# Rework of the GLA/SWA layer kernel: on-chip transposes moved from the tensor engine to SP-queue DMA, the previous-half state prologue reordered, and the last down-projection and layer norm rescheduled

A Trainium2 kernel in raw Bass for eight cores, reviewed for correctness before it was run.

## The reference

~~~python
import math
import jax, jax.numpy as jnp
from jax import lax
import numpy as np
D_MODEL = 2048
BATCH = 4
SEQ = 4096
DEPTH = 1
D_MIX = D_MODEL
D_GLA = D_MIX // 2
D_SWA = D_MIX - D_GLA
GLA_HEADS = 4
GLA_DK = D_GLA // 2 // GLA_HEADS
GLA_DV = D_GLA // GLA_HEADS
GLA_KW = GLA_HEADS * GLA_DK
GATE_RANK = 16
GATE_TAU = 16.0
GLA_CHUNK = 64
SWA_HEAD_DIM = 64
SWA_Q_HEADS = D_SWA // SWA_HEAD_DIM
SWA_KV_HEADS = 2
SWA_GROUP = SWA_Q_HEADS // SWA_KV_HEADS
SWA_KVW = SWA_KV_HEADS * SWA_HEAD_DIM
WINDOW = 128
D_FF = 4 * D_MODEL
SPLITS = (GLA_KW, GLA_KW, D_GLA, D_GLA, GATE_RANK, D_SWA, SWA_KVW, SWA_KVW)
D_IN = sum(SPLITS)
ALPHA = (2 * DEPTH) ** 0.25
BETA = (8 * DEPTH) ** -0.25
LN_EPS = 1e-5
RMS_EPS = 1e-5
kernel_name = "hybrid_gla_swa_sink_deepnorm"
def split_points():
    pts, acc = [], 0
    for s in SPLITS[:-1]:
        acc += s
        pts.append(acc)
    return pts
def layer_norm(x, g, b):
    xf = x.astype(jnp.float32)
    mu = jnp.mean(xf, axis=-1, keepdims=True)
    var = jnp.mean(jnp.square(xf - mu), axis=-1, keepdims=True)
    y = (xf - mu) * lax.rsqrt(var + LN_EPS) * g.astype(jnp.float32) + b.astype(jnp.float32)
    return y.astype(x.dtype)
def gla_mixer(q, k, v, gk, g_out, norm_w):
    B, S, H, dk = q.shape
    dv = v.shape[-1]
    C = GLA_CHUNK
    nc = S // C
    def to_chunks(t):
        return t.astype(jnp.float32).reshape(B, nc, C, H, t.shape[-1]).transpose(1, 0, 3, 2, 4)
    qc = to_chunks(q) * (dk ** -0.5)
    kc, vc, gc = to_chunks(k), to_chunks(v), to_chunks(gk)
    bc = jnp.cumsum(gc, axis=3)
    causal = jnp.tril(jnp.ones((C, C), dtype=bool))
    def step(state, inp):
        qb, kb, vb, bb = inp
        o_inter = jnp.einsum('bhcd,bhde->bhce', qb * jnp.exp(bb), state)
        diff = bb[:, :, :, None, :] - bb[:, :, None, :, :]
        decay = jnp.exp(jnp.where(causal[:, :, None], diff, -jnp.inf))
        attn = jnp.einsum('bhijd,bhjd->bhij', qb[:, :, :, None, :] * decay, kb)
        o_intra = jnp.einsum('bhij,bhje->bhie', attn, vb)
        b_last = bb[:, :, -1:, :]
        k_dec = kb * jnp.exp(b_last - bb)
        new_state = state * jnp.exp(b_last[:, :, 0, :, None]) + jnp.einsum('bhcd,bhce->bhde', k_dec, vb)
        return new_state, o_inter + o_intra
    state0 = jnp.zeros((B, H, dk, dv), jnp.float32)
    _, oc = lax.scan(step, state0, (qc, kc, vc, bc))
    o = oc.transpose(1, 0, 3, 2, 4).reshape(B, S, H, dv)
    o = o * lax.rsqrt(jnp.mean(jnp.square(o), axis=-1, keepdims=True) + RMS_EPS)
    o = o * norm_w.astype(jnp.float32) * jax.nn.silu(g_out.astype(jnp.float32))
    return o.reshape(B, S, H * dv).astype(q.dtype)
def swa_mixer(q, k, v, sinks):
    B, S, _, dh = q.shape
    W = WINDOW
    nb = S // W
    qb = q.astype(jnp.float32).reshape(B, nb, W, SWA_KV_HEADS, SWA_GROUP, dh)
    def band(t):
        tb = t.astype(jnp.float32).reshape(B, nb, W, SWA_KV_HEADS, dh)
        prev = jnp.concatenate([jnp.zeros_like(tb[:, :1]), tb[:, :-1]], axis=1)
        return jnp.concatenate([prev, tb], axis=2)
    kb, vb = band(k), band(v)
    s = jnp.einsum('bnqhgd,bnkhd->bnhgqk', qb, kb) * (dh ** -0.5)
    qi = jnp.arange(W)[:, None]
    kj = jnp.arange(2 * W)[None, :]
    in_window = (kj > qi) & (kj <= qi + W)
    blk = jnp.arange(nb)[:, None, None]
    valid = in_window[None] & ((blk > 0) | (kj[None] >= W))
    s = jnp.where(valid[None, :, None, None], s, -jnp.inf)
    sink = sinks.astype(jnp.float32).reshape(SWA_KV_HEADS, SWA_GROUP)[None, None, :, :, None, None]
    m = jnp.maximum(jnp.max(s, axis=-1, keepdims=True), sink)
    p = jnp.exp(s - m)
    denom = jnp.sum(p, axis=-1, keepdims=True) + jnp.exp(sink - m)
    o = jnp.einsum('bnhgqk,bnkhd->bnqhgd', p / denom, vb)
    return o.reshape(B, S, SWA_Q_HEADS * dh).astype(q.dtype)
def setup_inputs(seed: int = 0) -> dict:
    key = jax.random.key(seed)
    ks = jax.random.split(key, 12)
    f32 = jnp.float32
    x = jax.random.normal(ks[0], (BATCH, SEQ, D_MODEL), f32)
    col_scale = np.concatenate([np.full((s,), BETA if i in (2, 6, 7) else 1.0, np.float32)
                                for i, s in enumerate(SPLITS)])
    w_in = jax.random.normal(ks[1], (DEPTH, D_MODEL, D_IN), f32) * (D_MODEL ** -0.5) * jnp.asarray(col_scale)
    w_gk2 = jax.random.normal(ks[2], (DEPTH, GATE_RANK, GLA_KW), f32) * (GATE_RANK ** -0.5)
    b_gk = 0.1 * jax.random.normal(ks[3], (DEPTH, GLA_KW), f32)
    gla_norm_w = 1.0 + 0.02 * jax.random.normal(ks[4], (DEPTH, GLA_DV), f32)
    swa_sinks = 0.5 * jax.random.normal(ks[5], (DEPTH, SWA_Q_HEADS), f32)
    w_out = jax.random.normal(ks[6], (DEPTH, D_MIX, D_MODEL), f32) * (D_MIX ** -0.5) * BETA
    ln1_g = 1.0 + 0.02 * jax.random.normal(ks[7], (DEPTH, D_MODEL), f32)
    ln1_b = 0.02 * jax.random.normal(ks[8], (DEPTH, D_MODEL), f32)
    w_up = jax.random.normal(ks[9], (DEPTH, D_MODEL, D_FF), f32) * (D_MODEL ** -0.5)
    w_down = jax.random.normal(ks[10], (DEPTH, D_FF, D_MODEL), f32) * (D_FF ** -0.5) * BETA
    k2 = jax.random.split(ks[11], 2)
    ln2_g = 1.0 + 0.02 * jax.random.normal(k2[0], (DEPTH, D_MODEL), f32)
    ln2_b = 0.02 * jax.random.normal(k2[1], (DEPTH, D_MODEL), f32)
    return {"x": x, "w_in": w_in, "w_gk2": w_gk2, "b_gk": b_gk, "gla_norm_w": gla_norm_w,
            "swa_sinks": swa_sinks, "w_out": w_out, "ln1_g": ln1_g, "ln1_b": ln1_b,
            "w_up": w_up, "w_down": w_down, "ln2_g": ln2_g, "ln2_b": ln2_b}
def reference(x, w_in, w_gk2, b_gk, gla_norm_w, swa_sinks, w_out, ln1_g, ln1_b,
              w_up, w_down, ln2_g, ln2_b):
    B, S, _ = x.shape
    pts = split_points()
    for l in range(DEPTH):
        proj = jnp.einsum('bsd,de->bse', x, w_in[l])
        q_g, k_g, v_g, g_g, gk_lo, q_s, k_s, v_s = jnp.split(proj, pts, axis=-1)
        gk = jax.nn.log_sigmoid((jnp.einsum('bsr,rk->bsk', gk_lo, w_gk2[l]) + b_gk[l]).astype(jnp.float32)) / GATE_TAU
        gla_out = gla_mixer(q_g.reshape(B, S, GLA_HEADS, GLA_DK),
                            k_g.reshape(B, S, GLA_HEADS, GLA_DK),
                            v_g.reshape(B, S, GLA_HEADS, GLA_DV),
                            gk.reshape(B, S, GLA_HEADS, GLA_DK),
                            g_g.reshape(B, S, GLA_HEADS, GLA_DV),
                            gla_norm_w[l])
        swa_out = swa_mixer(q_s.reshape(B, S, SWA_Q_HEADS, SWA_HEAD_DIM),
                            k_s.reshape(B, S, SWA_KV_HEADS, SWA_HEAD_DIM),
                            v_s.reshape(B, S, SWA_KV_HEADS, SWA_HEAD_DIM),
                            swa_sinks[l])
        mix = jnp.einsum('bse,ed->bsd', jnp.concatenate([gla_out, swa_out], axis=-1), w_out[l])
        x = layer_norm(ALPHA * x + mix, ln1_g[l], ln1_b[l])
        hdn = jnp.square(jax.nn.relu(jnp.einsum('bsd,df->bsf', x, w_up[l])))
        ff = jnp.einsum('bsf,fd->bsd', hdn, w_down[l])
        x = layer_norm(ALPHA * x + ff, ln2_g[l], ln2_b[l])
    return x
~~~

## The kernel before

This version passed the check below.

Parts that the change does not touch are left out, as marked.

~~~python
import contextlib
import numpy as np
import concourse.bass as bass
import concourse.mybir as mybir
from concourse.bass_utils import run_bass_kernel_spmd
F32 = mybir.dt.float32
BF16 = mybir.dt.bfloat16
AF = mybir.ActivationFunctionType
ALU = mybir.AluOpType
D = 2048
NTOK = 2048
NT = 1024
DFF = 8192
ALPHA = 2.0 ** 0.25
LN_EPS = 1e-5
RMS_EPS = 1e-5
RING = 16384
ENGS = ["pe", "act", "dve", "pool", "sp"]
class Tile:
    __slots__ = ("name", "w", "r")
    def __init__(self, name):
        self.name = name
        self.w = None
        self.r = {}
class Op:
    __slots__ = ("eng", "idx", "fn", "waits", "signal", "stream", "sval")
GRAIN = {"xreg0": 256, "xreg1": 256, "small": 4, "bnst": 96, "negcC": 32, "eC": 32}
class Prog:
# ... lines 29 to 40 left out
    def pieces(self, ap):
# ... lines 42 to 68 left out
        return got
    def add(self, eng, fn, reads=(), writes=(), stream=None):
        op = Op()
        op.eng = eng
# ... lines 73 to 103 left out
        waits = []
        wd = self.waited[eng]
        for key, (val, d) in best.items():
            if val <= wd.get(key, -1):
                continue
            wd[key] = val
            waits.append(d)
            if d.stream is None:
                d.signal = True
# ... lines 113 to 121 left out
    def emit(self, block, sems_eng, sems_stream):
# ... lines 123 to 128 left out
        def run(h, e):
            for op in self.ops[e]:
# ... lines 131 to 134 left out
                if op.stream is not None:
                    ins.then_inc(sems_stream[op.stream], 16)
                elif op.signal:
                    ins.then_inc(sems_eng[e], 1)
# ... lines 139 to 146 left out
def advance(g):
# ... lines 148 to 150 left out
    except StopIteration:
        return False
def drive(main, *lights):
    debt = [0.0 for _ in lights]
    while advance(main):
# ... lines 156 to 161 left out
def build_program():
    nc = bass.Bass("TRN2", target_bir_lowering=False)
    def din(name, shape):
        return nc.dram_tensor(name, shape, F32, kind="ExternalInput").ap()
# ... lines 166 to 182 left out
    y = nc.dram_tensor("y", [NTOK, D], F32, kind="ExternalOutput").ap()
    es = contextlib.ExitStack()
    with es:
        def sb(name, shape, dtype):
            return es.enter_context(nc.sbuf_tensor(name, shape, dtype))
        WR = sb("wring", [128, RING], BF16)
        XR = [sb(f"xreg{i}", [128, 16384], BF16) for i in range(2)]
        RA = sb("racc", [128, 32768], BF16)
        EX = sb("rext", [128, 8192], BF16)
        EY = sb("rexu", [128, 4096], BF16)
# ... lines 193 to 209 left out
        ps = [es.enter_context(nc.psum_tensor(f"ps{i}", [128, 512], F32)) for i in range(8)]
        sems_eng = {e: es.enter_context(nc.semaphore(f"sem_{e}")) for e in ENGS}
# ... lines 212 to 218 left out
        qtT = [RA[:, 22528 + i * 1024: 22528 + (i + 1) * 1024] for i in range(2)]
        kd_tok = [RA[:, 24576 + i * 1024: 24576 + (i + 1) * 1024].rearrange("p (t d) -> p t d", d=128) for i in range(2)]
        v_tok = [r.rearrange("p (t e) -> p t e", e=256) for r in (RA[:, 26624:28672], EY[:, 2048:4096])]
        gw = f32v(RA, 28672, 2048).rearrange("p (t e) -> p t e", e=256)
        PT = [EX[:, i * 512:(i + 1) * 512] for i in range(8)]
        swtmp = [f32v(EX, 4096 + i * 1024, 512) for i in range(2)]
        kdT = [EX[:, 6144 + i * 512: 6144 + (i + 1) * 512] for i in range(2)]
        At4 = [EX[:, 7168 + i * 512: 7168 + (i + 1) * 512] for i in range(2)]
        gla_h = [EY[:, 1024 + i * 256:1280 + i * 256] for i in range(4)]
        gkloT = EY[:, 0:1024]
        vsT_h = [tmpr_t[:, i, 0:256].bitcast(BF16) for i in range(2)]
        junk = tmpr_t[:, 0, 0:128].bitcast(BF16)
        tmpr = [tmpr_t[:, i, :] for i in range(2)]
        x1b = [EY[:, i * 2048:(i + 1) * 2048] for i in range(2)]
        x_tok = RA[:, 12288:20480].rearrange("p (t e) -> p t e", e=2048)
        kd_all = [RA[:, 20480 + i * 2048:22528 + i * 2048].rearrange("p (t e) -> p t e", e=512) for i in range(2)]
        kd_tmp = [EY[:, 1024 + i * 512:1536 + i * 512] for i in range(4)]
        wg_prev = EY[:, 3072:3584].rearrange("p (k n) -> p k n", n=32)
        wkv_prev = EX[:, 0:4096].rearrange("p (k n) -> p k n", n=256)
        m_part = [f32v(r, o, 4096).rearrange("p (k e) -> p k e", e=512) for r, o in ((RA, 24576), (EX, 0))]
        m_all = XR[1][:, 0:8192].rearrange("p (k e) -> p k e", e=512)
        wv_prev = [XR[1][:, 8192 + i * 4096:12288 + i * 4096].rearrange("p (k n) -> p k n", n=256) for i in range(2)]
        gbc = f32v(EX, 0, 2048)
        bbc = f32v(EX, 4096, 2048)
        XV = [XR[i][:, :].rearrange("p (k t) -> p k t", k=16) for i in range(2)]
        acc = [f32v(RA, t * 4096, 2048) for t in range(8)]
        def record(P, wplan):
            T = P.t
            wlog = []
            bank_ctr = [0]
            def next_bank():
# ... lines 250 to 253 left out
            def next_small(n=1):
                if n > 1 and small_ctr[0] % n:
                    small_ctr[0] += n - small_ctr[0] % n
                i = small_ctr[0] % 64
                small_ctr[0] += n
                return small[:, i:i + n]
            def mm(out, lhsT, rhs, start, stop):
                P.add("pe", lambda h: h.matmul(out, lhsT=lhsT, rhs=rhs, start=start, stop=stop), [lhsT, rhs], [out])
            def tr(out, in_):
                P.add("pe", lambda h: h.transpose(out, in_, ident_b[:]), [in_, ident_b[:]], [out])
            def act(out, in_, func, bias=None, scale=None, accum_out=None):
                kw = {}
                rd = [in_]
# ... lines 267 to 278 left out
                P.add("act", lambda h: h.activation(out, in_, func, **kw), rd, wr)
            def tt(out, in0, in1, op):
                P.add("dve", lambda h: h.tensor_tensor(out, in0, in1, op), [in0, in1], [out])
            def ts(out, in0, s1, s2, op0, op1):
                rd = [in0] + [s for s in (s1, s2) if s is not None and not isinstance(s, float)]
                P.add("dve", lambda h: h.tensor_scalar(out, in0, s1, s2, op0, op1), rd, [out])
            def stt(out, in0, scalar, in1, op0, op1):
                rd = [in0, in1] + ([] if isinstance(scalar, float) else [scalar])
                P.add("dve", lambda h: h.scalar_tensor_tensor(out, in0, scalar, in1, op0, op1), rd, [out])
            def cp(eng, out, in_):
                if eng == "act":
                    P.add("act", lambda h: h.copy(out, in_), [in_], [out])
                else:
                    P.add(eng, lambda h: h.tensor_copy(out, in_), [in_], [out])
            def memset(out, v):
                P.add("dve", lambda h: h.memset(out, v), [], [out])
            def dma(q, stream, out, in_, reads, writes):
                P.add(q, lambda h: h.dma_start(out=out, in_=in_), reads, writes, stream=stream)
            walloc = []
# ... lines 298 to 309 left out
            def w_view(lo, nk, ncols):
                return WR[:, lo:lo + nk * ncols].rearrange("p (k n) -> p k n", n=ncols)
            def issue_w():
                while wissued[0] < min(len(wplan), wcap[0]):
                    j = wissued[0]
# ... lines 315 to 321 left out
            def load_w(src_ap, nk, ncols):
                i = len(wlog)
                wlog.append((src_ap, nk, ncols))
                if wplan is None:
                    return i, w_view(0, nk, ncols)
                issue_w()
                assert wissued[0] > i
                return i, w_view(alloc_w(i)[0], nk, ncols)
            def release_w(i):
                if wplan is not None:
                    wrel.add(i)
                    issue_w()
            xq = []
            def queue_half(src, pi, half, reg, dest):
                for kg in range(4):
                    out = XV[reg][:, kg * 4:(kg + 1) * 4, dest * 512:(dest + 1) * 512]
                    piece = src[pi * 8 + half * 4 + kg].rearrange("p (k t) -> p k t", k=4)
                    xq.append((f"x{half * 4 + kg}", out, piece))
            def issue_x(n):
                for _ in range(min(n, len(xq))):
                    s, out, in_ = xq.pop(0)
                    dma("pool", s, out, in_, [], [out])
            def load_piece(stream, out, in_):
                dma("pool", stream, out, in_.rearrange("p (k n) -> p k n", n=out.shape[2]), [], [out])
            dma("pool", "c1", ident_b[:], ident_in, [], [ident_b[:]])
            queue_half(xT_prev, 1, 1, 1, 1)
            issue_x(4)
            dma("pool", "c0", wgk2_b[:], w_gk2, [], [wgk2_b[:]])
            load_piece("c7", wg_prev, w_kv[:, 4096:4608])
            dma("sp", "c2", negb[:], b_gk, [], [negb[:]])
            dma("sp", "c3", pat_f[:], scanpat, [], [pat_f[:]])
            dma("sp", "c4", normw_bc[:], normw.partition_broadcast(128), [], [normw_bc[:]])
            dma("sp", "c5", sinkexp[:], sinks, [], [sinkexp[:]])
            memset(ones_b[:], 1.0)
            ts(negb[:], negb[:], -1.0, None, ALU.mult, ALU.bypass)
            late = []
            def ks_copies(bk, c0, n):
                for g in range(2):
                    for d in range(2):
                        cp("dve" if g else "act", ksT[d * 64:(d + 1) * 64, g, c0:c0 + n], bk[g * 64:(g + 1) * 64, 0:n])
            def prev_state():
                wks = [load_w(w_gla[h * 3][:, 0:2048], 16, 128) for h in range(4)]
                load_piece("c8", wkv_prev, w_kv[:, 0:4096])
                queue_half(xT_prev, 1, 0, 1, 0)
                queue_half(xT_prev, 0, 1, 0, 0)
                queue_half(xT_prev, 0, 0, 0, 1)
                issue_x(12)
                dma("pool", "c6", masks_b[:].rearrange("p a b -> p (a b)"), masks, [], [masks_b[:]])
                wcap[0] = 6
                blocks = [XV[1][:, :, 512:1024], XV[1][:, :, 0:512], XV[0][:, :, 0:512], XV[0][:, :, 512:1024]]
                def x_rows(b, kg2):
                    for tq in range(4):
                        bkb = next_bank()[:, :].bitcast(BF16)
                        for j in range(8):
                            tr(bkb[:, j * 128:(j + 1) * 128], blocks[b][:, kg2 * 8 + j, tq * 128:(tq + 1) * 128])
                        cp("act" if tq % 2 else "dve", x_tok[:, tq, kg2 * 1024:(kg2 + 1) * 1024], bkb)
                def gates(b):
                    bk = next_bank()
                    for j in range(4):
                        for i in range(4):
                            mm(bk[32 * i:32 * (i + 1), :], wg_prev[:, 4 * i + j, :], blocks[b][:, 4 * i + j, :], j == 0, j == 3)
                    cp("act", gkloT[:, 0:512], bk[:, :])
                def decays(b):
                    s0 = (1 - b % 2) * 4
                    hs = slice(s0 * 128, s0 * 128 + 512)
                    for h in range(4):
                        bk = next_bank()
                        mm(bk[:, :], wgk2_b[:, h * 128:(h + 1) * 128], gkloT[:, 0:512], True, True)
                        tf = tmpf[h]
                        act(tf, bk[:, :], AF.Exp, bias=negb[:, h:h + 1], scale=-1.0)
                        act(tf, tf, AF.Ln, bias=1.0)
                        P.add("dve", lambda hh, o=c_f[:, h, hs], d0=pat_f[:, :], d1=tf:
                              hh.tensor_tensor_scan(o, d0, d1, 0.0, ALU.mult, ALU.add), [pat_f[:, :], tf],
                              [c_f[:, h, hs]])
                    ts(negcC[:, :, s0:s0 + 4], c_f.rearrange("p h (c t) -> p h c t", t=128)[:, :, s0:s0 + 4, 127],
                       -1.0 / 16.0, None, ALU.mult, ALU.bypass)
                    for j in range(s0 + 3, s0 - 1, -1):
                        if b > 0 or j < 7:
                            tt(negcC[:, :, j], negcC[:, :, j], negcC[:, :, (j + 1) % 8], ALU.add)
                def keys(b):
                    s0 = (1 - b % 2) * 4
                    def rows(h):
                        bkb = next_bank()[:, :].bitcast(BF16)
                        for j in range(4):
                            tr(bkb[:, j * 128:(j + 1) * 128], kd_tmp[h][:, j * 128:(j + 1) * 128])
                        cp("dve" if h % 2 else "act", kd_all[b % 2][:, :, h * 128:(h + 1) * 128],
                           bkb[:, 0:512].rearrange("p (t d) -> p t d", t=4))
                    for h in range(4):
                        bk = next_bank()
                        for kc in range(16):
                            mm(bk[:, :], wks[h][1][:, kc, :], blocks[b][:, kc, :], kc == 0, kc == 15)
                        tf = tmpf[h]
                        for j in range(4):
                            act(tf[:, j * 128:(j + 1) * 128], c_f[:, h, (s0 + j) * 128:(s0 + j + 1) * 128], AF.Exp,
                                bias=negcC[:, h, s0 + j:s0 + j + 1], scale=1.0 / 16.0)
                        tt(kd_tmp[h], bk[:, :], tf, ALU.mult)
                        if h:
                            rows(h - 1)
                    return rows
                def sums(b, dcs):
                    for dc in dcs:
                        bk = next_bank()
                        for t in range(4):
                            mm(bk[:, :], x_tok[:, t, dc * 128:(dc + 1) * 128], kd_all[b % 2][:, t, :], t == 0, t == 3)
                        mp = m_part[dc // 8][:, dc % 8, :]
                        if b == 0:
                            cp("act" if dc % 2 else "dve", mp, bk[:, :])
                        else:
                            tt(m_all[:, dc, :] if b == 3 else mp, mp, bk[:, :], ALU.add)
                x_rows(0, 0)
                gates(0)
                x_rows(0, 1)
                decays(0)
                rows = keys(0)
                bk = next_bank()
                for kc in range(16):
                    mm(bk[:, 0:128], wkv_prev[:, kc, 0:128], blocks[0][:, kc, 384:512], kc == 0, kc == 15)
                ks_copies(bk, 0, 128)
                rows(3)
                bk = next_bank()
                for kc in range(16):
                    mm(bk[:, 0:128], blocks[0][:, kc, 384:512], wkv_prev[:, kc, 128:256], kc == 0, kc == 15)
                cp("act", vs[:, 0, :], bk[:, 0:128])
                for b in range(4):
                    sums(b, range(0, 8))
                    if b < 3:
                        x_rows(b + 1, 0)
                        gates(b + 1)
                    sums(b, range(8, 16))
                    if b < 3:
                        decays(b + 1)
                        x_rows(b + 1, 1)
                        keys(b + 1)(3)
                    if b == 0:
                        for h in range(2):
                            load_piece(f"wo{h}", wv_prev[h], w_gla[h * 3 + 1])
                    if b == 1:
                        queue_half(xT_own, 0, 0, 0, 0)
                        issue_x(4)
                    if b == 2:
                        wcap[0] = 1 << 30
                        for wi, _ in wks:
                            release_w(wi)
                        queue_half(xT_own, 0, 1, 0, 1)
                        issue_x(4)
                wvs = [(None, wv_prev[0]), (None, wv_prev[1])] + [load_w(w_gla[h * 3 + 1], 16, 256) for h in (2, 3)]
                for h in range(4):
                    bk = next_bank()
                    for kc in range(16):
                        mm(bk[:, 0:256], m_all[:, kc, h * 128:(h + 1) * 128], wvs[h][1][:, kc, :], kc == 0, kc == 15)
                    cp("dve", S_f[:, h, :], bk[:, 0:256])
                    cp("act", S_b[:, h, :], S_f[:, h, :])
                    if h >= 2:
                        release_w(wvs[h][0])
            def do_pass(p):
                pi = p % 2
                first_own = p == 2
                tok0 = pi * NT
                xT = XV[p % 2]
                mixT = XV[(p + 1) % 2]
                def proj_fm(wv, c0, m, half, bk):
                    for kc in range(16):
                        mm(bk[0:m, :], wv[:, kc, c0:c0 + m], xT[:, kc, half * 512:(half + 1) * 512], kc == 0, kc == 15)
                def proj_tm(wv, c0, n, t, out_ap):
                    for kc in range(16):
                        mm(out_ap, xT[:, kc, t * 128:(t + 1) * 128], wv[:, kc, c0:c0 + n], kc == 0, kc == 15)
# ... lines 488 to 494 left out
                def decay_unit(half):
                    hs = slice(half * 512, (half + 1) * 512)
                    for h in range(4):
# ... lines 498 to 500 left out
                        act(tf, bk[:, :], AF.Exp, bias=negb[:, h:h + 1], scale=-1.0)
                        act(tf, tf, AF.Ln, bias=1.0)
                        P.add("dve", lambda hh, o=c_f[:, h, hs], d0=pat_f[:, :], d1=tf:
                              hh.tensor_tensor_scan(o, d0, d1, 0.0, ALU.mult, ALU.add), [pat_f[:, :], tf],
                              [c_f[:, h, hs]])
                def misc():
                    w1i, wall = load_w(w_kv, 1, 4608)
                    w1 = wall[:, 0, 0:4096].rearrange("p (k n) -> p k n", n=256)
                    wg1 = wall[:, 0, 4096:4608].rearrange("p (k n) -> p k n", n=32)
                    issue_x(8)
                    for half in range(2):
                        bv = next_bank()
                        proj_fm(w1, 128, 128, half, bv)
                        cp("act", vsT_h[half], bv[:, :])
                        yield
                        bk = next_bank()
                        proj_fm(w1, 0, 128, half, bk)
                        ks_copies(bk, 128 + half * 512, 512)
                        yield
                        bkb = next_bank()[:, :].bitcast(BF16)
                        for j in range(4):
                            tr(bkb[:, j * 128:(j + 1) * 128], vsT_h[half][:, j * 128:(j + 1) * 128])
                        cp("act", vs[:, 1 + half * 4: 5 + half * 4, :], bkb[:, 0:512].rearrange("p (t e) -> p t e", t=4))
                    for half in range(2):
                        gk_unit(wg1, half)
                        yield
                    for half in range(2):
                        decay_unit(half)
                        yield
                    release_w(w1i)
                    ts(negcC[:].rearrange("p h c -> p (h c)"),
                       c_f.rearrange("p h (c t) -> p (h c) t", t=128)[:, :, 127], -1.0 / 16.0, None, ALU.mult, ALU.bypass)
                    act(eC[:].rearrange("p h c -> p (h c)"), negcC[:].rearrange("p h c -> p (h c)"), AF.Exp)
                def gla_proj(h):
                    hb = h % 2
                    def kd_transposes(half):
                        bkb = next_bank()[:, :].bitcast(BF16)
                        for j in range(4):
                            tr(bkb[:, j * 128:(j + 1) * 128], kdT[half][:, j * 128:(j + 1) * 128])
                        cp("act", kd_tok[hb][:, half * 4:(half + 1) * 4, :], bkb[:, 0:512].rearrange("p (t d) -> p t d", t=4))
                    ki, wkq = load_w(w_gla[h * 3], 32, 128)
                    wk, wq = wkq[:, 0:16], wkq[:, 16:32]
                    def k_step(half):
                        bk = next_bank()
                        proj_fm(wk, 0, 128, half, bk)
                        tf = tmpf[half]
                        act(tf, c_f[:, h, half * 512:(half + 1) * 512], AF.Exp, scale=1.0 / 16.0)
                        tt(ktT[hb][:, half * 512:(half + 1) * 512], bk[:, :], tf, ALU.mult)
                        tf = tmpf[2 + half]
                        for j in range(4):
                            cj = half * 4 + j
                            act(tf[:, j * 128:(j + 1) * 128], c_f[:, h, cj * 128:(cj + 1) * 128], AF.Exp,
                                bias=negcC[:, h, cj:cj + 1], scale=1.0 / 16.0)
                        tt(kdT[half], bk[:, :], tf, ALU.mult)
                    def v_step(tq):
                        bk = next_bank()
                        for j in range(2):
                            proj_tm(wv, 0, 256, tq * 2 + j, bk[:, j * 256:(j + 1) * 256])
                        cp("dve" if tq % 2 else "act", v_tok[hb][:, tq * 2:tq * 2 + 2, :], bk[:, :].rearrange("p (t e) -> p t e", t=2))
                    k_step(0)
                    yield
                    k_step(1)
                    kd_transposes(0)
                    yield
                    for half in range(2):
                        bk = next_bank()
                        proj_fm(wq, 0, 128, half, bk)
                        tf = tmpf[half]
                        act(tf, c_f[:, h, half * 512:(half + 1) * 512], AF.Exp, scale=-1.0 / 16.0)
                        stt(qtT[hb][:, half * 512:(half + 1) * 512], bk[:, :], 128.0 ** -0.5, tf, ALU.mult, ALU.mult)
                        if half == 0:
                            kd_transposes(1)
                        else:
                            release_w(ki)
                        yield
                    vi, wv = load_w(w_gla[h * 3 + 1], 16, 256)
                    for tq in range(4):
                        v_step(tq)
                        if tq == 3:
                            release_w(vi)
                        yield
                    gi, wg = load_w(w_gla[h * 3 + 2], 16, 256)
                    for tq in range(4):
                        bk = next_bank()
                        for j in range(2):
                            proj_tm(wg, 0, 256, tq * 2 + j, bk[:, j * 256:(j + 1) * 256])
                        tf = tmpf[2 + tq % 2]
                        act(tf, bk[:, :], AF.Exp, scale=-1.0)
# ... lines 589 to 596 left out
                def gla_chunks(h):
                    hb = h % 2
                    def chunk(t):
                        half = t // 4
                        bo = next_bank()
                        mm(bo[:, 0:256], At4[half][:, (t % 4) * 128:(t % 4 + 1) * 128], v_tok[hb][:, t, :], True, False)
                        mm(bo[:, 0:256], qtT[hb][:, t * 128:(t + 1) * 128], S_b[:, h, :], False, True)
                        bu = next_bank()
                        mm(bu[:, 0:256], kd_tok[hb][:, t, :], v_tok[hb][:, t, :], True, True)
                        stt(S_f[:, h, :], S_f[:, h, :], eC[:, h, t:t + 1], bu[:, 0:256], ALU.mult, ALU.add)
                        ss = next_small()
                        act(junk, bo[:, 0:256], AF.Square, accum_out=ss)
                        cp("act", S_b[:, h, :], S_f[:, h, :])
                        ln_ = next_small()
                        act(ln_, ss, AF.Ln, bias=RMS_EPS, scale=1.0 / 256.0)
                        rs = next_small()
                        act(rs, ln_, AF.Exp, scale=-0.5)
                        stt(gla_h[t % 4], bo[:, 0:256], rs, gw[:, t, :], ALU.mult, ALU.mult)
                    def tpose(t):
                        bkb = next_bank()[:, :].bitcast(BF16)
                        for ec in range(2):
                            tr(bkb[:, ec * 128:(ec + 1) * 128], gla_h[t % 4][:, ec * 128:(ec + 1) * 128])
                        cp("act" if t % 2 else "dve", mixT[:, 2 * h:2 * h + 2, t * 128:(t + 1) * 128],
                           bkb[:, 0:256].rearrange("p (e t) -> p e t", e=2))
                    for half in range(2):
                        bk = next_bank()
                        for j in range(4):
                            t = half * 4 + j
                            mm(bk[:, j * 128:(j + 1) * 128], ktT[hb][:, t * 128:(t + 1) * 128],
                               qtT[hb][:, t * 128:(t + 1) * 128], True, True)
                        tt(At4[half].rearrange("p (c t) -> p c t", c=4), bk[:, :].rearrange("p (c t) -> p c t", c=4),
                           masks_b[:, 0, :].unsqueeze(1).to_broadcast([128, 4, 128]), ALU.mult)
                    yield
                    for t in range(10):
                        if t > 1:
                            tpose(t - 2)
                        if t < 8:
                            chunk(t)
                        yield
                def swa_proj(g):
                    wq2 = [load_w(w_qs[g * 2 + pr], 16, 256) for pr in range(2)]
                    for half in range(2):
                        for c in range(4):
                            bk = next_bank()
                            proj_fm(wq2[c // 2][1], (c % 2) * 128, 128, half, bk)
                            cp("dve" if c % 2 else "act", qsT[g][:, c, half * 512:(half + 1) * 512], bk[:, :])
                            if half == 1 and c % 2:
                                release_w(wq2[c // 2][0])
                            yield
                def swa_blocks(g):
# ... lines 647 to 698 left out
                drive(gla_proj(0), (b0, 0.75))
                drive(gla_proj(1), (b0, 0.4), (g0, 1.0))
                drive(g0)
                drive(gla_proj(2), (b0, 0.3), (g1, 1.0))
                drive(g1)
                drive(b0)
                drive(gla_proj(3), (g2, 1.0))
                drive(g2)
                for t in range(4):
                    load_res(t)
                qs1 = swa_proj(1)
                for i in range(8):
                    advance(qs1)
                    advance(g3)
                    if i in (2, 4, 6):
                        advance(g3)
                    if i >= 4:
                        advance(b1)
                        advance(b1)
                drive(qs1)
                drive(g3)
                wo = {}
                wov = {}
                for q in range(4):
                    for kh in range(2):
                        if q < 2:
                            wo[q, kh], wov[q, kh] = load_w(w_out[q * 2 + kh], 8, 512)
                        else:
                            lo = (q - 2) * 8192 + kh * 4096
                            out = XR[p % 2][:, lo:lo + 4096].rearrange("p (k n) -> p k n", n=512)
                            dma("pool", f"wo{q * 2 + kh}", out, w_out[q * 2 + kh].rearrange("p (k n) -> p k n", n=512), [], [out])
                            wov[q, kh] = out
                def op_unit(q, t):
# ... lines 732 to 736 left out
                    P.add("dve", lambda hh, o=bnst[:, t, q, :], i=zq: hh.bn_stats(o, i), [zq], [bnst[:, t, q, :]])
                def stats(t):
                    mv = next_small(2)
                    st = bnst[:, t].rearrange("p a b -> p (a b)")
# ... lines 741 to 745 left out
                    return mv[:, 0:1], rs
                def centre(t, mu):
                    stt(acc[t], acc[t], mu, gbc, ALU.subtract, ALU.mult)
                def rescale(t, rs):
                    stt(acc[t], acc[t], rs, bbc, ALU.mult, ALU.add)
                def load_affine(i):
# ... lines 752 to 765 left out
                def end_tile(t):
                    mu, rs = stats(t)
                    def last():
                        rescale(t, rs)
                        act(x1b[t % 2], acc[t], AF.Copy)
                        due1.append((unit[0] + 2, t))
                    ops1.append(lambda: centre(t, mu))
                    ops1.append(last)
                def end_unit():
                    if due1 and due1[0][0] <= unit[0]:
                        to_x1T(due1.pop(0)[1])
                    if ops1:
                        ops1.pop(0)()
                    unit[0] += 1
                def ln2(t):
                    mu, rs = stats(t)
                    yield
                    centre(t, mu)
                    yield
                    rescale(t, rs)
                    dma("sp", f"y{t}", y[tok0 + t * 128: tok0 + (t + 1) * 128, :], acc[t], [acc[t]], [])
                    yield
                lns = []
                def late_step():
                    while lns and not advance(lns[0]):
                        lns.pop(0)
                for q in range(4):
# ... lines 793 to 818 left out
                hdn = XV[p % 2]
                def up_unit(wv, fcl, fc, half):
                    bk = next_bank()
                    for kc in range(16):
# ... lines 823 to 828 left out
                for s in range(4):
# ... lines 830 to 850 left out
                    if s == 3 and pi == 0:
                        for half in range(2):
                            queue_half(xT_own, 1, half, (p + 1) % 2, half)
                    def down_unit(q, t, wd):
                        bk = next_bank()
                        for fc in range(16):
                            mm(bk[:, :], hdn[:, fc, t * 128:(t + 1) * 128], wd[fc // 8][1][:, fc % 8, :], fc == 0, fc == 15)
                        zq = acc[t][:, q * 512:(q + 1) * 512]
                        if s == 0:
                            stt(zq, zq, ALPHA, bk[:, :], ALU.mult, ALU.add)
                        else:
                            tt(zq, zq, bk[:, :], ALU.add)
                        if s == 3:
                            P.add("dve", lambda hh, o=bnst[:, t, q, :], i=zq: hh.bn_stats(o, i), [zq], [bnst[:, t, q, :]])
                    def down_w(q):
                        return [load_w(w_down[s * 8 + q * 2 + fh], 8, 512) for fh in range(2)]
                    rows = s == 3 and pi == 1
                    for q in range(2 if rows else 4):
                        wd = down_w(q)
                        issue_x(2)
                        for t in range(8):
                            down_unit(q, t, wd)
                            if s == 3 and q == 3:
                                g = ln2(t)
                                advance(g)
                                lns.append(g)
                                if t % 3:
                                    late_step()
                        release_w(wd[0][0])
                        release_w(wd[1][0])
                    if rows:
                        wds = [down_w(q) for q in (2, 3)]
                        for t in range(8):
                            for i in range(2):
                                down_unit(2 + i, t, wds[i])
                            drive(ln2(t))
                        for wd in wds:
                            release_w(wd[0][0])
                            release_w(wd[1][0])
                late.extend(lns)
            prev_state()
            for p in (2, 3):
                do_pass(p)
            P.add("sp", lambda h: h.nop(), [T("stream", f"y{t}") for t in range(8)], [])
            return wlog
        plan = record(Prog(), None)
        P = Prog()
        record(P, plan)
        for s in P.streams:
            sems_stream[s] = es.enter_context(nc.semaphore(f"sem_{s}"))
        block = es.enter_context(nc.Block())
        P.emit(block, sems_eng, sems_stream)
    return nc
def host_layout(x, w_in, w_gk2, b_gk, gla_norm_w, swa_sinks, w_out, ln1_g, ln1_b, w_up, w_down, ln2_g, ln2_b):
    f = np.float32
    w = np.asarray(w_in[0], f)
# ... lines 907 to 953 left out
    in_maps = []
    def pieces(rows):
        return np.ascontiguousarray(rows.reshape(4, 512, 4, 4, 128).transpose(0, 2, 4, 3, 1).reshape(16, 128, 2048))
    for c in range(8):
# ... lines 958 to 967 left out
_NC_CACHE = {}
def kernel(x, w_in, w_gk2, b_gk, gla_norm_w, swa_sinks, w_out, ln1_g, ln1_b, w_up, w_down, ln2_g, ln2_b):
    in_maps = host_layout(x, w_in, w_gk2, b_gk, gla_norm_w, swa_sinks, w_out, ln1_g, ln1_b, w_up, w_down, ln2_g, ln2_b)
    if "nc" not in _NC_CACHE:
# ... lines 972 to 979 left out
~~~

## The change

The change frees the tensor engine and PSUM banks by transposing the SWA values, the decayed GLA keys and the GLA head outputs with transposing DMAs on the SP queue, rotated over twelve completion streams. The previous-half prologue uses one 512-token scan per block, so each head needs one Exp instead of four. Its loads are reordered so that early blocks arrive sooner, with `wkv_prev` parked in the still empty slot of block 3. In the last pass, the down weights for q=1 and q=2 are preloaded into the free activation region, three column blocks run per token tile, and the final output store is split in two.

~~~diff
--- before.py
+++ after.py
@@ -229,19 +229,19 @@
         vsT_h = [tmpr_t[:, i, 0:256].bitcast(BF16) for i in range(2)]
         junk = tmpr_t[:, 0, 0:128].bitcast(BF16)
         tmpr = [tmpr_t[:, i, :] for i in range(2)]
         x1b = [EY[:, i * 2048:(i + 1) * 2048] for i in range(2)]
+        XV = [XR[i][:, :].rearrange("p (k t) -> p k t", k=16) for i in range(2)]
         x_tok = RA[:, 12288:20480].rearrange("p (t e) -> p t e", e=2048)
         kd_all = [RA[:, 20480 + i * 2048:22528 + i * 2048].rearrange("p (t e) -> p t e", e=512) for i in range(2)]
         kd_tmp = [EY[:, 1024 + i * 512:1536 + i * 512] for i in range(4)]
         wg_prev = EY[:, 3072:3584].rearrange("p (k n) -> p k n", n=32)
-        wkv_prev = EX[:, 0:4096].rearrange("p (k n) -> p k n", n=256)
+        wkv_prev = XV[0][:, :, 512:768]
         m_part = [f32v(r, o, 4096).rearrange("p (k e) -> p k e", e=512) for r, o in ((RA, 24576), (EX, 0))]
         m_all = XR[1][:, 0:8192].rearrange("p (k e) -> p k e", e=512)
         wv_prev = [XR[1][:, 8192 + i * 4096:12288 + i * 4096].rearrange("p (k n) -> p k n", n=256) for i in range(2)]
         gbc = f32v(EX, 0, 2048)
         bbc = f32v(EX, 4096, 2048)
-        XV = [XR[i][:, :].rearrange("p (k t) -> p k t", k=16) for i in range(2)]
         acc = [f32v(RA, t * 4096, 2048) for t in range(8)]
         def record(P, wplan):
             T = P.t
             wlog = []
@@ -330,8 +330,13 @@
             def release_w(i):
                 if wplan is not None:
                     wrel.add(i)
                     issue_w()
+            tctr = [0]
+            def dtr(out, in_):
+                i = tctr[0] % 12
+                tctr[0] += 1
+                P.add("sp", lambda h: h.dma_start(out=out, in_=in_, transpose=True), [in_], [out], stream=f"t{i}")
             xq = []
             def queue_half(src, pi, half, reg, dest):
                 for kg in range(4):
                     out = XV[reg][:, kg * 4:(kg + 1) * 4, dest * 512:(dest + 1) * 512]
@@ -348,9 +353,9 @@
             issue_x(4)
             dma("pool", "c0", wgk2_b[:], w_gk2, [], [wgk2_b[:]])
             load_piece("c7", wg_prev, w_kv[:, 4096:4608])
             dma("sp", "c2", negb[:], b_gk, [], [negb[:]])
-            dma("sp", "c3", pat_f[:], scanpat, [], [pat_f[:]])
+            memset(pat_f[:], 1.0)
             dma("sp", "c4", normw_bc[:], normw.partition_broadcast(128), [], [normw_bc[:]])
             dma("sp", "c5", sinkexp[:], sinks, [], [sinkexp[:]])
             memset(ones_b[:], 1.0)
             ts(negb[:], negb[:], -1.0, None, ALU.mult, ALU.bypass)
@@ -360,22 +365,20 @@
                     for d in range(2):
                         cp("dve" if g else "act", ksT[d * 64:(d + 1) * 64, g, c0:c0 + n], bk[g * 64:(g + 1) * 64, 0:n])
             def prev_state():
                 wks = [load_w(w_gla[h * 3][:, 0:2048], 16, 128) for h in range(4)]
+                queue_half(xT_prev, 1, 0, 1, 0)
+                issue_x(4)
                 load_piece("c8", wkv_prev, w_kv[:, 0:4096])
-                queue_half(xT_prev, 1, 0, 1, 0)
                 queue_half(xT_prev, 0, 1, 0, 0)
-                queue_half(xT_prev, 0, 0, 0, 1)
-                issue_x(12)
-                dma("pool", "c6", masks_b[:].rearrange("p a b -> p (a b)"), masks, [], [masks_b[:]])
-                wcap[0] = 6
+                issue_x(4)
                 blocks = [XV[1][:, :, 512:1024], XV[1][:, :, 0:512], XV[0][:, :, 0:512], XV[0][:, :, 512:1024]]
                 def x_rows(b, kg2):
                     for tq in range(4):
                         bkb = next_bank()[:, :].bitcast(BF16)
                         for j in range(8):
                             tr(bkb[:, j * 128:(j + 1) * 128], blocks[b][:, kg2 * 8 + j, tq * 128:(tq + 1) * 128])
-                        cp("act" if tq % 2 else "dve", x_tok[:, tq, kg2 * 1024:(kg2 + 1) * 1024], bkb)
+                        cp("act" if tq % 2 and b else "dve", x_tok[:, tq, kg2 * 1024:(kg2 + 1) * 1024], bkb)
                 def gates(b):
                     bk = next_bank()
                     for j in range(4):
                         for i in range(4):
@@ -392,13 +395,11 @@
                         act(tf, tf, AF.Ln, bias=1.0)
                         P.add("dve", lambda hh, o=c_f[:, h, hs], d0=pat_f[:, :], d1=tf:
                               hh.tensor_tensor_scan(o, d0, d1, 0.0, ALU.mult, ALU.add), [pat_f[:, :], tf],
                               [c_f[:, h, hs]])
-                    ts(negcC[:, :, s0:s0 + 4], c_f.rearrange("p h (c t) -> p h c t", t=128)[:, :, s0:s0 + 4, 127],
-                       -1.0 / 16.0, None, ALU.mult, ALU.bypass)
-                    for j in range(s0 + 3, s0 - 1, -1):
-                        if b > 0 or j < 7:
-                            tt(negcC[:, :, j], negcC[:, :, j], negcC[:, :, (j + 1) % 8], ALU.add)
+                    ts(negcC[:, :, b], c_f[:, :, s0 * 128 + 511], -1.0 / 16.0, None, ALU.mult, ALU.bypass)
+                    if b:
+                        tt(negcC[:, :, b], negcC[:, :, b], negcC[:, :, b - 1], ALU.add)
                 def keys(b):
                     s0 = (1 - b % 2) * 4
                     def rows(h):
                         bkb = next_bank()[:, :].bitcast(BF16)
@@ -410,11 +411,9 @@
                         bk = next_bank()
                         for kc in range(16):
                             mm(bk[:, :], wks[h][1][:, kc, :], blocks[b][:, kc, :], kc == 0, kc == 15)
                         tf = tmpf[h]
-                        for j in range(4):
-                            act(tf[:, j * 128:(j + 1) * 128], c_f[:, h, (s0 + j) * 128:(s0 + j + 1) * 128], AF.Exp,
-                                bias=negcC[:, h, s0 + j:s0 + j + 1], scale=1.0 / 16.0)
+                        act(tf, c_f[:, h, s0 * 128:s0 * 128 + 512], AF.Exp, bias=negcC[:, h, b:b + 1], scale=1.0 / 16.0)
                         tt(kd_tmp[h], bk[:, :], tf, ALU.mult)
                         if h:
                             rows(h - 1)
                     return rows
@@ -432,17 +431,9 @@
                 gates(0)
                 x_rows(0, 1)
                 decays(0)
                 rows = keys(0)
-                bk = next_bank()
-                for kc in range(16):
-                    mm(bk[:, 0:128], wkv_prev[:, kc, 0:128], blocks[0][:, kc, 384:512], kc == 0, kc == 15)
-                ks_copies(bk, 0, 128)
                 rows(3)
-                bk = next_bank()
-                for kc in range(16):
-                    mm(bk[:, 0:128], blocks[0][:, kc, 384:512], wkv_prev[:, kc, 128:256], kc == 0, kc == 15)
-                cp("act", vs[:, 0, :], bk[:, 0:128])
                 for b in range(4):
                     sums(b, range(0, 8))
                     if b < 3:
                         x_rows(b + 1, 0)
@@ -452,10 +443,24 @@
                         decays(b + 1)
                         x_rows(b + 1, 1)
                         keys(b + 1)(3)
                     if b == 0:
+                        bk = next_bank()
+                        for kc in range(16):
+                            mm(bk[:, 0:128], wkv_prev[:, kc, 0:128], blocks[0][:, kc, 384:512], kc == 0, kc == 15)
+                        ks_copies(bk, 0, 128)
+                        bk = next_bank()
+                        for kc in range(16):
+                            mm(bk[:, 0:128], blocks[0][:, kc, 384:512], wkv_prev[:, kc, 128:256], kc == 0, kc == 15)
+                        cp("act", vs[:, 0, :], bk[:, 0:128])
+                        queue_half(xT_prev, 0, 0, 0, 1)
+                        issue_x(4)
+                        dma("pool", "c6", masks_b[:].rearrange("p a b -> p (a b)"), masks, [], [masks_b[:]])
                         for h in range(2):
                             load_piece(f"wo{h}", wv_prev[h], w_gla[h * 3 + 1])
+                        wcap[0] = 6
+                        if wplan is not None:
+                            issue_w()
                     if b == 1:
                         queue_half(xT_own, 0, 0, 0, 0)
                         issue_x(4)
                     if b == 2:
@@ -463,8 +468,9 @@
                         for wi, _ in wks:
                             release_w(wi)
                         queue_half(xT_own, 0, 1, 0, 1)
                         issue_x(4)
+                dma("sp", "c3", pat_f[:], scanpat, [], [pat_f[:]])
                 wvs = [(None, wv_prev[0]), (None, wv_prev[1])] + [load_w(w_gla[h * 3 + 1], 16, 256) for h in (2, 3)]
                 for h in range(4):
                     bk = next_bank()
                     for kc in range(16):
@@ -511,17 +517,14 @@
                     for half in range(2):
                         bv = next_bank()
                         proj_fm(w1, 128, 128, half, bv)
                         cp("act", vsT_h[half], bv[:, :])
+                        dtr(vs[:, 1 + half * 4:5 + half * 4, :], vsT_h[half])
                         yield
                         bk = next_bank()
                         proj_fm(w1, 0, 128, half, bk)
                         ks_copies(bk, 128 + half * 512, 512)
                         yield
-                        bkb = next_bank()[:, :].bitcast(BF16)
-                        for j in range(4):
-                            tr(bkb[:, j * 128:(j + 1) * 128], vsT_h[half][:, j * 128:(j + 1) * 128])
-                        cp("act", vs[:, 1 + half * 4: 5 + half * 4, :], bkb[:, 0:512].rearrange("p (t e) -> p t e", t=4))
                     for half in range(2):
                         gk_unit(wg1, half)
                         yield
                     for half in range(2):
@@ -532,13 +535,8 @@
                        c_f.rearrange("p h (c t) -> p (h c) t", t=128)[:, :, 127], -1.0 / 16.0, None, ALU.mult, ALU.bypass)
                     act(eC[:].rearrange("p h c -> p (h c)"), negcC[:].rearrange("p h c -> p (h c)"), AF.Exp)
                 def gla_proj(h):
                     hb = h % 2
-                    def kd_transposes(half):
-                        bkb = next_bank()[:, :].bitcast(BF16)
-                        for j in range(4):
-                            tr(bkb[:, j * 128:(j + 1) * 128], kdT[half][:, j * 128:(j + 1) * 128])
-                        cp("act", kd_tok[hb][:, half * 4:(half + 1) * 4, :], bkb[:, 0:512].rearrange("p (t d) -> p t d", t=4))
                     ki, wkq = load_w(w_gla[h * 3], 32, 128)
                     wk, wq = wkq[:, 0:16], wkq[:, 16:32]
                     def k_step(half):
                         bk = next_bank()
@@ -551,27 +549,25 @@
                             cj = half * 4 + j
                             act(tf[:, j * 128:(j + 1) * 128], c_f[:, h, cj * 128:(cj + 1) * 128], AF.Exp,
                                 bias=negcC[:, h, cj:cj + 1], scale=1.0 / 16.0)
                         tt(kdT[half], bk[:, :], tf, ALU.mult)
+                        dtr(kd_tok[hb][:, half * 4:(half + 1) * 4, :], kdT[half])
                     def v_step(tq):
                         bk = next_bank()
                         for j in range(2):
                             proj_tm(wv, 0, 256, tq * 2 + j, bk[:, j * 256:(j + 1) * 256])
                         cp("dve" if tq % 2 else "act", v_tok[hb][:, tq * 2:tq * 2 + 2, :], bk[:, :].rearrange("p (t e) -> p t e", t=2))
                     k_step(0)
                     yield
                     k_step(1)
-                    kd_transposes(0)
                     yield
                     for half in range(2):
                         bk = next_bank()
                         proj_fm(wq, 0, 128, half, bk)
                         tf = tmpf[half]
                         act(tf, c_f[:, h, half * 512:(half + 1) * 512], AF.Exp, scale=-1.0 / 16.0)
                         stt(qtT[hb][:, half * 512:(half + 1) * 512], bk[:, :], 128.0 ** -0.5, tf, ALU.mult, ALU.mult)
-                        if half == 0:
-                            kd_transposes(1)
-                        else:
+                        if half == 1:
                             release_w(ki)
                         yield
                     vi, wv = load_w(w_gla[h * 3 + 1], 16, 256)
                     for tq in range(4):
@@ -611,14 +607,9 @@
                         act(ln_, ss, AF.Ln, bias=RMS_EPS, scale=1.0 / 256.0)
                         rs = next_small()
                         act(rs, ln_, AF.Exp, scale=-0.5)
                         stt(gla_h[t % 4], bo[:, 0:256], rs, gw[:, t, :], ALU.mult, ALU.mult)
-                    def tpose(t):
-                        bkb = next_bank()[:, :].bitcast(BF16)
-                        for ec in range(2):
-                            tr(bkb[:, ec * 128:(ec + 1) * 128], gla_h[t % 4][:, ec * 128:(ec + 1) * 128])
-                        cp("act" if t % 2 else "dve", mixT[:, 2 * h:2 * h + 2, t * 128:(t + 1) * 128],
-                           bkb[:, 0:256].rearrange("p (e t) -> p e t", e=2))
+                        dtr(mixT[:, 2 * h:2 * h + 2, t * 128:(t + 1) * 128], gla_h[t % 4])
                     for half in range(2):
                         bk = next_bank()
                         for j in range(4):
                             t = half * 4 + j
@@ -626,13 +617,10 @@
                                qtT[hb][:, t * 128:(t + 1) * 128], True, True)
                         tt(At4[half].rearrange("p (c t) -> p c t", c=4), bk[:, :].rearrange("p (c t) -> p c t", c=4),
                            masks_b[:, 0, :].unsqueeze(1).to_broadcast([128, 4, 128]), ALU.mult)
                     yield
-                    for t in range(10):
-                        if t > 1:
-                            tpose(t - 2)
-                        if t < 8:
-                            chunk(t)
+                    for t in range(8):
+                        chunk(t)
                         yield
                 def swa_proj(g):
                     wq2 = [load_w(w_qs[g * 2 + pr], 16, 256) for pr in range(2)]
                     for half in range(2):
@@ -709,9 +697,9 @@
                 qs1 = swa_proj(1)
                 for i in range(8):
                     advance(qs1)
                     advance(g3)
-                    if i in (2, 4, 6):
+                    if i == 4:
                         advance(g3)
                     if i >= 4:
                         advance(b1)
                         advance(b1)
@@ -776,8 +764,17 @@
                         to_x1T(due1.pop(0)[1])
                     if ops1:
                         ops1.pop(0)()
                     unit[0] += 1
+                def ln2_last(t):
+                    mu, rs = stats(t)
+                    rows = slice(tok0 + t * 128, tok0 + (t + 1) * 128)
+                    cuts = [slice(0, D)] if t < 7 else [slice(0, 1024), slice(1024, D)]
+                    for c in cuts:
+                        stt(acc[t][:, c], acc[t][:, c], mu, gbc[:, c], ALU.subtract, ALU.mult)
+                    for i, c in enumerate(cuts):
+                        stt(acc[t][:, c], acc[t][:, c], rs, bbc[:, c], ALU.mult, ALU.add)
+                        dma("sp", f"z{t}" if i else f"y{t}", y[rows, c], acc[t][:, c], [acc[t][:, c]], [])
                 def ln2(t):
                     mu, rs = stats(t)
                     yield
                     centre(t, mu)
@@ -864,11 +861,17 @@
                             P.add("dve", lambda hh, o=bnst[:, t, q, :], i=zq: hh.bn_stats(o, i), [zq], [bnst[:, t, q, :]])
                     def down_w(q):
                         return [load_w(w_down[s * 8 + q * 2 + fh], 8, 512) for fh in range(2)]
                     rows = s == 3 and pi == 1
-                    for q in range(2 if rows else 4):
+                    early = [[], []]
+                    if rows:
+                        for i in range(4):
+                            wv = XR[(p + 1) % 2][:, i * 4096:(i + 1) * 4096].rearrange("p (k n) -> p k n", n=512)
+                            load_piece(f"wo{i}", wv, w_down[s * 8 + 2 + i])
+                            early[i // 2].append((None, wv))
+                    for q in range(1 if rows else 4):
                         wd = down_w(q)
-                        issue_x(2)
+                        issue_x(3)
                         for t in range(8):
                             down_unit(q, t, wd)
                             if s == 3 and q == 3:
                                 g = ln2(t)
@@ -878,21 +881,20 @@
                                     late_step()
                         release_w(wd[0][0])
                         release_w(wd[1][0])
                     if rows:
-                        wds = [down_w(q) for q in (2, 3)]
+                        wds = early + [down_w(3)]
                         for t in range(8):
-                            for i in range(2):
-                                down_unit(2 + i, t, wds[i])
-                            drive(ln2(t))
-                        for wd in wds:
-                            release_w(wd[0][0])
-                            release_w(wd[1][0])
+                            for i in range(3):
+                                down_unit(1 + i, t, wds[i])
+                            ln2_last(t)
+                        for wi, _ in wds[2]:
+                            release_w(wi)
                 late.extend(lns)
             prev_state()
             for p in (2, 3):
                 do_pass(p)
-            P.add("sp", lambda h: h.nop(), [T("stream", f"y{t}") for t in range(8)], [])
+            P.add("sp", lambda h: h.nop(), [T("stream", f"{c}{t}") for c in "yz" for t in range(8)], [])
             return wlog
         plan = record(Prog(), None)
         P = Prog()
         record(P, plan)
~~~

## The check

The check is the build for the chip, then a run in the instruction-level simulator with its race detector on. The run must end, and the outputs must be finite and agree with the reference within bounds. The ways it can end:

A. it passes
B. a data race: two accesses to the same memory (SBUF, PSUM or DRAM) that nothing orders, a PSUM bank conflict among them
C. a semaphore race: a wait that different increments can meet, or an increment or clear that is not ordered with a wait and can change what the wait sees
D. deadlock or hang: instructions wait on each other for ever, whether the build finds the cycle, the simulator stops, or the run times out
E. NaN or inf turns up in an output or on the way
F. wrong values: finite, but they differ from the reference by more than the check allows
G. a read of memory that was never written or still holds another tile's data, or an access out of bounds
H. the build refuses the kernel: no space, an operand or instruction that the hardware rules do not allow, or a check of the builder such as low-precision accumulation
I. the chip stops the program with an error

## The review, before the run

**DMA transposes (`dtr`), the highest risk.** All come from SP, so there is one transposing stream. The Trainium skill's DMA page forbids two such streams in flight, not several transposes on one queue. Dtype is bf16, there are 128 partitions, and visible offsets are multiples of 256 bytes.
- `kd_tok[hb][:, half*4:(half+1)*4, :]` from `kdT[half]` must give out[p,t,d] = in[d,t*128+p]. The removed PE code gave exactly this, and so it does for `vs` and `mixT`.
- The doubt is whether the builder accepts a 2-D source with a 3-D destination and blocks it this way. No shown line settles it. This place deserves the least trust.

**Ordering of the transposes.** `dtr` declares `[in_]` and `[out]`. The tracker keys DMA dependencies by stream, which the old `y` stores and `x` loads already exercised.
- `gla_h[t % 4]` is rewritten four chunks later and `kdT[half]` one head later. Both rewrites are write-after-read on the stream.
- There are 42 transposes per pass (2 + 8 + 32), 84 in all, seven per semaphore. Stream reuse is serialised as for `x0`..`x7`.
- `kd_tok[hb]` is written one step earlier than before, but `drive(g0)` and `drive(g1)` precede the next user of the same `hb`.

**Deadlock.** Each engine runs in record order and waits only on operations recorded earlier. A blocked SP queue costs time but cannot close a cycle.

**Generator counts.** `gla_chunks` now yields 1 + 8 times. The manual loop gives `g3` 8 + 1 advances, then `drive(g3)`. Fewer banks are drawn between yields.

**Prologue buffers.**
- `wkv_prev = XV[0][:, :, 512:768]` lies in block 3. Its matmuls come before `queue_half(xT_prev, 0, 0, 0, 1)` in the `b == 0` branch, and `x_rows(3, 0)` runs only in b=2.
- Those matmuls also read `blocks[0]` in XR[1], and `wv_prev` overwrites XR[1] from 8192 up. The `wv_prev` loads are recorded after them and after `keys(1)`.
- `m_part[1]` in EX no longer overlaps `wkv_prev`.
- Ring use with `wcap[0] = 6` is 4×2048 + 2×4096 = 16384, exactly RING. No `load_w` falls between the first four and that line.

**Decay arithmetic.** With `pat_f` all ones, the scan runs over 512 tokens. `c_f[:, :, s0 * 128 + 511]` is the block total, index 1023 for b=0 and 511 for b=1.
- `negcC[:, :, b]` adds column b-1, so it holds minus the summed totals of this block and all later tokens. Exp(c/16 + negcC) is the decay to the end of the half.
- Exponents are at most about zero. Values of c are a few hundred in fp32, so the rounding is harmless.
- `scanpat` is loaded after the last prologue scan with a tracked write, before `decay_unit`. `misc` rewrites all of `negcC`.

**Last pass.** `early` loads `w_down[s * 8 + 2 + i]`: i=0,1 are q=1 and i=2,3 are q=2. `wds[i]` then pairs with `1 + i`.
- The destination is XR[0] (`(p + 1) % 2`), and `hdn` is in XR[1]. The tracker orders the load after the last up matmuls.
- In `ln2_last`, both halves are centred and then each is rescaled and stored. Tile 7 uses `y7` and `z7`. The final nop reads both families.
- `issue_x(3)` over four q still drains eight pieces.

**Uninitialised reads.** None found: `pat_f`, `vs[:, 0]` and `masks_b` are all written before use.

**Semaphores and space.** About 13 to 15 streams are added against the 256 semaphores on the core, of which some are reserved. No SBUF or PSUM is added.

Chances: A 0.63, B 0.06, C 0.02, D 0.03, E 0.02, F 0.10, G 0.02, H 0.11, I 0.01.
Forecast: A.

## The result

The version passed the check. It also gave the right result on a Trainium2 chip.

## Which parts matter

Each of these was run through the same check:

- the change without its part at lines 352 to 400 (from `dma("sp", "c3", pat_f[:], scanpat, [], [pat_f[:]])`) of the kernel before: read memory that it had not written, or went out of bounds ("RuntimeError: Attempt to read data for sbuf tensor negcC (id: 25) accessed memory that's uninitialized")
- the change without its part at lines 414 to 467 (from `for j in range(4):`) of the kernel before: read memory that it had not written, or went out of bounds ("RuntimeError: Attempt to read data for sbuf tensor negcC (id: 25) accessed memory that's uninitialized")

## Why

The version passes, and the chip run gave the right values. The two runs with a part left out pin down one coupling, `negcC`. The other points below rest on the code.

**The index of `negcC`.** The old prologue wrote columns `s0:s0 + 4`, one per 128-token chunk. The new `decays(b)` writes one column: `ts(negcC[:, :, b], c_f[:, :, s0 * 128 + 511], -1.0 / 16.0, ...)`. The new `keys(b)` reads the same one: `bias=negcC[:, h, b:b + 1]`.
- Without the part at lines 352 to 400, the old writer fills columns 4 to 7 for block 0 (`s0 = (1 - b % 2) * 4 = 4`), while the new reader wants column 0.
- Without the part at lines 414 to 467, the new writer fills column 0, while the old reader starts at column 4.
- Both runs stopped on an uninitialised `negcC`. Either side alone is wrong; together they agree.

**The value in it.** `memset(pat_f[:], 1.0)` makes the scan run over all 512 tokens, so position `s0 * 128 + 511` is the block total. Blocks run backwards in time. Adding `negcC[:, :, b - 1]` therefore gives the decay to the end of the half, with exponents at most about zero. `scanpat` is loaded after the last prologue scan and before `decay_unit` needs it. Loading it at the start instead would be expected to give finite wrong decays (not run alone).

**The place of `wkv_prev`.** Its matmuls now follow `sums(0, range(8, 16))`, which writes `m_part[1]` in EX, where the weights used to lie. A move out of that part of EX, here to `XV[0][:, :, 512:768]`, is therefore required. That space belongs to block 3, so `queue_half(xT_prev, 0, 0, 0, 1)` must come after the matmuls, and it does. Loading block 3 earlier would have replaced the weights in an ordered way, so a race detector need not object (not run alone).

**The transposes.** `dtr` declares `[in_]` and `[out]`, so reuse of `kdT`, `gla_h` and `vsT_h` waits for the DMA. There are 2 + 8 + 32 = 42 per pass and 84 in all, seven on each of twelve streams. All are issued from SP. The passing run settles that the builder takes a 2-D source with a 3-D destination and blocks it like the removed PE code.

**The last pass.** `w_down[s * 8 + 2 + i]` puts q=1 in `early[0]` and q=2 in `early[1]`. With `down_w(3)` last, `down_unit(1 + i, t, wds[i])` pairs each column block with its weights. The loads go to XR[0] while `hdn` is in XR[1]. All four `bn_stats` of a tile precede `ln2_last(t)`. The final nop reads both the `y` and `z` streams.

**What is not settled.** No run isolates the transposes, the `wkv_prev` move, the late `scanpat` load or the last pass. The first failure also hides any later one in the two partial runs. No timing is shown.

## On a chip

A simulator pass alone may leave open whether transposing DMAs disturb each other: the Trainium skill's DMA page describes silent corruption when two transposing descriptor streams are in flight together. In the lines shown, all transposes are issued from SP, which makes one stream, and the run on a Trainium2 chip gave the right result. How often that chip run was repeated is not shown.

## The review in hindsight

The forecast was right. The deciding steps were the check of `dtr` against the removed PE transposes by index, the order of the `wkv_prev` matmuls before block 3 is loaded, and the reading of `negcC` as a running sum from the end of the half. The doubt about the 3-D transpose destination was fair, because no shown line settles it; the run does.

One real gap is in the line "Uninitialised reads. None found: `pat_f`, `vs[:, 0]` and `masks_b` are all written before use." It omits `negcC`, the buffer on which both partial runs stopped. The review described the new writer `negcC[:, :, b]` but never set it beside the reader `negcC[:, h, b:b + 1]` with a column number. For block 0 that comparison is column 0 against column 0, and it would have closed the point by two lines of code.

## What to carry to other kernels

When a change alters how a small table is indexed, list every writer and reader with actual column numbers for the first trip; here either side left in its old form read an unwritten column. Include such small tables in the uninitialised-read check, not only the large buffers. When transposes move to DMA, confirm that all of them come from one issuing queue, since the Trainium skill's DMA page says two transposing streams in flight can corrupt both outputs without an error.
